# A change to a kernel

A Trainium2 kernel in Tile. Each change is traced through the code before it is run; then its result is given, and at the end why.

## The inputs

From the reference program:

~~~python
D_MODEL = 1024
BATCH = 1
SEQ = 256
DEPTH = 2
N_HEADS = 16
N_KV_HEADS = 4
HEAD_DIM = D_MODEL // N_HEADS
GROUP = N_HEADS // N_KV_HEADS
QKV_DIM = (N_HEADS + 2 * N_KV_HEADS) * HEAD_DIM
ROT_DIM = HEAD_DIM // 4
ROPE_THETA = 500000.0
MOBA_BLOCK = 256
MOBA_TOPK = 3
MOBA_QCHUNK = 16
SWA_WINDOW = 128
D_FF = 3584
N_EXPERTS = 8
TOP_K = 2
PLE_DIM = 256
LN_EPS = 1e-5
N_EVEN = (DEPTH + 1) // 2
N_ODD = DEPTH // 2
kernel_name = "moba_swa_sink_deepnorm_moe_hybrid"
_drawn_inputs = setup_inputs
def setup_inputs(seed: int = 0) -> dict:
    key = jax.random.key(seed)
    ks = jax.random.split(key, 20)
    f32 = jnp.float32
    beta = (8.0 * DEPTH) ** -0.25
    def nrm(k, shape, fan_in, scale=1.0):
        return jax.random.normal(k, shape, f32) * (scale * fan_in ** -0.5)
    x = jax.random.normal(ks[0], (BATCH, SEQ, D_MODEL), f32)
    p = jax.random.normal(ks[1], (DEPTH, BATCH, SEQ, PLE_DIM), f32)
    positions = jnp.broadcast_to(jnp.arange(SEQ, dtype=jnp.int32)[None, :], (BATCH, SEQ))
    w_qkv = nrm(ks[2], (DEPTH, D_MODEL, QKV_DIM), D_MODEL)
    w_o = nrm(ks[3], (DEPTH, N_HEADS * HEAD_DIM, D_MODEL), N_HEADS * HEAD_DIM, beta)
    ln_mix_g = 1.0 + 0.05 * jax.random.normal(ks[4], (DEPTH, D_MODEL), f32)
    ln_mix_b = 0.02 * jax.random.normal(ks[5], (DEPTH, D_MODEL), f32)
    ln_ffn_g = 1.0 + 0.05 * jax.random.normal(ks[6], (DEPTH, D_MODEL), f32)
    ln_ffn_b = 0.02 * jax.random.normal(ks[7], (DEPTH, D_MODEL), f32)
    sinks = 0.5 * jax.random.normal(ks[8], (N_ODD, N_HEADS), f32)
    w_ffn_gate = nrm(ks[9], (N_EVEN, D_MODEL, D_FF), D_MODEL)
    w_ffn_up = nrm(ks[10], (N_EVEN, D_MODEL, D_FF), D_MODEL)
    w_ffn_down = nrm(ks[11], (N_EVEN, D_FF, D_MODEL), D_FF, beta)
    w_router = nrm(ks[12], (N_ODD, D_MODEL, N_EXPERTS), D_MODEL)
    w_exp_gate = nrm(ks[13], (N_ODD, N_EXPERTS, D_MODEL, D_FF), D_MODEL)
    w_exp_up = nrm(ks[14], (N_ODD, N_EXPERTS, D_MODEL, D_FF), D_MODEL)
    w_exp_down = nrm(ks[15], (N_ODD, N_EXPERTS, D_FF, D_MODEL), D_FF, beta)
    w_ple_proj = nrm(ks[16], (DEPTH, PLE_DIM, D_MODEL), PLE_DIM, 0.5)
    w_ple_gate = nrm(ks[17], (DEPTH, D_MODEL, D_MODEL), D_MODEL)
    return {"x": x, "p": p, "positions": positions, "w_qkv": w_qkv, "w_o": w_o,
            "ln_mix_g": ln_mix_g, "ln_mix_b": ln_mix_b, "ln_ffn_g": ln_ffn_g, "ln_ffn_b": ln_ffn_b,
            "sinks": sinks, "w_ffn_gate": w_ffn_gate, "w_ffn_up": w_ffn_up, "w_ffn_down": w_ffn_down,
            "w_router": w_router, "w_exp_gate": w_exp_gate, "w_exp_up": w_exp_up, "w_exp_down": w_exp_down,
            "w_ple_proj": w_ple_proj, "w_ple_gate": w_ple_gate}
def setup_inputs(seed=0):
    import zlib
    import numpy as np
    out = dict(_drawn_inputs(seed))
    spreads = {}
    factors = {'sinks': 8.0}
    for name, (base, spread) in spreads.items():
        noise = np.random.default_rng([zlib.crc32(name.encode()), seed]).standard_normal(out[name].shape)
        drawn = base * np.exp(spread * noise) if base else spread * noise
        out[name] = __import__('jax').numpy.asarray(drawn.astype(out[name].dtype))
    for name, factor in factors.items():
        out[name] = (out[name] * factor).astype(out[name].dtype)
    return out
~~~

## The kernel

This version passes the check below.

~~~python
import math
from contextlib import ExitStack
import numpy as np
import concourse.bass as bass
import concourse.tile as tile
from concourse import mybir
from concourse._compat import with_exitstack
from concourse.masks import make_identity
F32 = mybir.dt.float32
F32R = mybir.dt.float32r
BF16 = mybir.dt.bfloat16
I32 = mybir.dt.int32
U32 = mybir.dt.uint32
AF = mybir.ActivationFunctionType
ALU = mybir.AluOpType
AX = mybir.AxisListType
PSUM = bass.MemoryType.PSUM
P = 128
D = 1024
S = 256
NT = S // P
KD = D // P
NH, NKV, DH = 16, 4, 64
NQ = NH * DH
NK = NKV * DH
QKV = NQ + 2 * NK
ROT = DH // 4
HALF = ROT // 2
THETA = 500000.0
DFF = 3584
NE = 8
PLE = 256
DEPTH = 2
EPS = 1e-5
ALPHA = (2.0 * DEPTH) ** 0.25
NEG = -1e30
CB = 512
NFC = DFF // CB
C = 128
RAW, HL = 3, 4
PIECE = 1024
@with_exitstack
def trunk(ctx: ExitStack, tc: tile.TileContext, a: dict, out: bass.AP):
    nc = tc.nc
    const = ctx.enter_context(tc.tile_pool(name="const", bufs=1))
    act = ctx.enter_context(tc.tile_pool(name="act", bufs=1))
    wraw = ctx.enter_context(tc.tile_pool(name="wraw", bufs=1))
    whl = ctx.enter_context(tc.tile_pool(name="whl", bufs=1))
    ps = ctx.enter_context(tc.tile_pool(name="ps", bufs=1, space=PSUM))
    def acc_bank(name):
        return ps.tile([P, CB], F32, tag="acc", bufs=4, name=name)
    def gu_bank(name):
        return ps.tile([P, CB], F32, tag="gu", bufs=2, name=name)
    def tr_bank(name):
        return ps.tile([P, CB], F32, tag="tr", bufs=2, name=name)
    def dram(t, offset, ap):
        return bass.AP(tensor=t.tensor, offset=t.offset + offset, ap=ap)
    rings = [(wraw, "raw", RAW, whl, "", HL)]
    turn = {"raw": 0, "hl": 0}
    def ring_slot(kind):
        n = turn[kind]
        turn[kind] += 1
        sizes = [r[:3] if kind == "raw" else r[3:] for r in rings]
        k = n % sum(z[2] for z in sizes)
        for z in sizes:
            if k < z[2]:
                return z
            k -= z[2]
    def own_ring(pool, nraw, nhl):
        rings.append((pool, "xraw", nraw, pool, "x", nhl))
        turn["raw"] = turn["hl"] = 0
    def drop_ring():
        rings.pop()
        turn["raw"] = turn["hl"] = 0
    def w_load(src, row0, nk, width, col0, cols, name, parts=1):
        pool, tag, size = ring_slot("raw")
        raw = pool.tile([P, 2048], F32, tag=tag, bufs=size, name=f"raw_{name}")
        m = nk // parts
        for i in range(parts):
            nc.sync.dma_start(
                raw[:, i * m * cols:(i + 1) * m * cols].rearrange("p (k c) -> p k c", c=cols),
                dram(src, (row0 + i * m * P) * width + col0, [[width, P], [P * width, m], [1, cols]]),
            )
        return raw, nk, cols, name
    def w_split(loaded, piece=PIECE, on=None):
        raw, nk, cols, name = loaded
        on = on or nc.vector
        pool, tag, size = ring_slot("hl")
        hi = pool.tile([P, 2048], F32R, tag=tag + "hi", bufs=size, name=f"hi_{name}")
        lo = pool.tile([P, 2048], F32R, tag=tag + "lo", bufs=size, name=f"lo_{name}")
        n = nk * cols
        for i in range(n // piece):
            cs = slice(i * piece, (i + 1) * piece)
            nc.scalar.activation(hi[:, cs], raw[:, cs], AF.Copy)
            on.tensor_tensor(lo[:, cs], raw[:, cs], hi[:, cs].bitcast(F32), op=ALU.subtract)
        return (hi[:, :n].rearrange("p (k c) -> p k c", c=cols),
                lo[:, :n].rearrange("p (k c) -> p k c", c=cols))
    def w_unit(*args, parts=1, piece=PIECE, on=None):
        return w_split(w_load(*args, parts=parts), piece, on)
    def mm3(o, xh, xl, wh, wl, start, stop):
        nc.tensor.matmul(o, xh, wh, start=start, stop=False)
        nc.tensor.matmul(o, xh, wl, start=False, stop=False)
        nc.tensor.matmul(o, xl, wh, start=False, stop=stop)
    def split_psum(hi, lo, src):
        nc.scalar.activation(hi, src, AF.Copy)
        nc.vector.tensor_tensor(lo, src, hi.bitcast(F32), op=ALU.subtract)
    x = []
    for t in range(NT):
        xt = act.tile([P, D], F32, tag=f"x{t}", name=f"x_in{t}")
        nc.sync.dma_start(xt, a["x"][0, t * P:(t + 1) * P, :])
        x.append(xt)
    ident = const.tile([P, P], F32, name="ident")
    make_identity(nc, ident)
    identb = const.tile([P, P], BF16, name="identb")
    nc.vector.tensor_copy(identb, ident)
    posi = const.tile([P, NT], I32, name="posi")
    nc.sync.dma_start(posi, a["positions"].rearrange("b (t p) -> p (b t)", p=P))
    m_own = const.tile([P, P], BF16, name="m_own")
    nc.gpsimd.memset(m_own, 0.0)
    nc.gpsimd.affine_select(m_own, m_own, pattern=[[-1, P]], compare_op=ALU.is_ge, fill=NEG,
                            base=0, channel_multiplier=1)
    m_two = []
    for i in range(DEPTH):
        m = const.tile([P, 2, P], BF16, name=f"m_two{i}")
        nc.gpsimd.memset(m, 0.0)
        if i % 2 == 1:
            nc.gpsimd.affine_select(m[:, 0, :], m[:, 0, :], pattern=[[1, P]],
                                    compare_op=ALU.is_gt, fill=NEG, base=0, channel_multiplier=-1)
        nc.gpsimd.affine_select(m[:, 1, :], m[:, 1, :], pattern=[[-1, P]],
                                compare_op=ALU.is_ge, fill=NEG, base=0, channel_multiplier=1)
        m_two.append(m)
    mhalf = const.tile([P, 1], F32, name="mhalf")
    nc.vector.memset(mhalf, -0.5)
    inv = (np.float32(1.0) / np.power(np.float32(THETA), np.arange(0, ROT, 2, dtype=np.float32) / np.float32(ROT))).astype(np.float32)
    invt = const.tile([P, NT, HALF], F32, name="invt")
    for j in range(HALF):
        nc.vector.memset(invt[:, :, j:j + 1], float(inv[j]))
    cosd = const.tile([P, NT, 2, HALF], F32, name="cosd")
    sinn = const.tile([P, NT, 2, HALF], F32, name="sinn")
    def rope_tables():
        posf = const.tile([P, NT], F32, name="posf")
        nc.vector.tensor_copy(posf, posi)
        ang = const.tile([P, NT, HALF], F32, name="ang")
        nc.vector.tensor_tensor(ang, invt, posf[:, :, None].to_broadcast([P, NT, HALF]), op=ALU.mult)
        w = [const.tile([P, NT, HALF], F32, name=f"rw{i}") for i in range(4)]
        kk, kh, kl, r = w
        magic = 12582912.0
        two_pi = 2.0 * math.pi
        def cut(v, bits):
            m, e = math.frexp(v)
            return math.ldexp(math.floor(m * 2.0 ** bits), e - bits)
        c1 = cut(two_pi, 12)
        c2 = cut(two_pi - c1, 12)
        c3 = two_pi - c1 - c2
        nc.vector.tensor_scalar(kk, ang, 1.0 / two_pi, magic, op0=ALU.mult, op1=ALU.add)
        nc.vector.tensor_scalar(kk, kk, magic, None, op0=ALU.subtract)
        nc.vector.tensor_scalar(kh, kk, 1.0 / 2048.0, magic, op0=ALU.mult, op1=ALU.add)
        nc.vector.tensor_scalar(kh, kh, magic, 2048.0, op0=ALU.subtract, op1=ALU.mult)
        nc.vector.tensor_tensor(kl, kk, kh, op=ALU.subtract)
        src = ang
        for n, cc in ((kh, c1), (kl, c1), (kh, c2), (kl, c2), (kk, c3)):
            nc.vector.scalar_tensor_tensor(r, n, -cc, src, op0=ALU.mult, op1=ALU.add)
            src = r
        lim = 3.1415925
        nc.vector.tensor_scalar(r, r, lim, -lim, op0=ALU.min, op1=ALU.max)
        nc.scalar.activation(sinn[:, :, 1, :], r, AF.Sin)
        nc.vector.tensor_scalar(sinn[:, :, 0, :], sinn[:, :, 1, :], -1.0, None, op0=ALU.mult)
        nc.vector.tensor_scalar(kk, r, -1.0, None, op0=ALU.mult)
        nc.vector.tensor_tensor(kk, kk, r, op=ALU.max)
        nc.vector.tensor_scalar(kk, kk, -1.0, math.pi / 2, op0=ALU.mult, op1=ALU.add)
        nc.scalar.activation(cosd[:, :, 0, :], kk, AF.Sin)
        nc.vector.tensor_copy(cosd[:, :, 1, :], cosd[:, :, 0, :])
    rope_tables()
    def transposed(xt, t, name):
        hi = act.tile([P, KD, P], F32R, tag="xTh", bufs=2, name=f"xTh_{name}{t}")
        lo = act.tile([P, KD, P], F32R, tag="xTl", bufs=2, name=f"xTl_{name}{t}")
        for h in range(2):
            pt = tr_bank(f"pt_{name}{t}{h}")
            for k in range(4):
                nc.tensor.transpose(pt[:, k * P:(k + 1) * P], xt[:, (4 * h + k) * P:(4 * h + k + 1) * P], ident)
            v = pt.rearrange("p (k t) -> p k t", k=4)
            split_psum(hi[:, 4 * h:4 * h + 4, :], lo[:, 4 * h:4 * h + 4, :], v)
        return hi, lo
    def ln_params(g, b, i):
        lg = act.tile([P, D], F32, tag="lng", name="lng")
        lb = act.tile([P, D], F32, tag="lnb", name="lnb")
        nc.sync.dma_start(lg, dram(g, i * D, [[0, P], [1, D]]))
        nc.sync.dma_start(lb, dram(b, i * D, [[0, P], [1, D]]))
        return lg, lb
    def layer_norm(z, lg, lb, xo, t):
        st = act.tile([P, 2, nc.vector.BN_STATS_DIM], F32, tag=f"st{t}", name="st")
        for c in range(2):
            nc.vector.bn_stats(st[:, c, :], z[:, c * CB:(c + 1) * CB])
        mv = act.tile([P, 4], F32, tag=f"mv{t}", name="mv")
        nc.vector.bn_aggr(mv[:, 0:2], st.rearrange("p a b -> p (a b)"))
        nc.vector.tensor_scalar(mv[:, 2:3], mv[:, 1:2], EPS, None, op0=ALU.add)
        nc.gpsimd.tensor_tensor(mv[:, 3:4], mv[:, 2:3], mhalf, op=ALU.pow)
        for c in range(2):
            cs = slice(c * CB, (c + 1) * CB)
            nc.vector.scalar_tensor_tensor(z[:, cs], z[:, cs], mv[:, 0:1], lg[:, cs], op0=ALU.subtract, op1=ALU.mult)
            nc.vector.scalar_tensor_tensor(xo[:, cs], z[:, cs], mv[:, 3:4], lb[:, cs], op0=ALU.mult, op1=ALU.add)
    def new_x(t, name):
        return act.tile([P, D], F32, tag=f"x{t}", name=f"{name}{t}")
    def ple_proj(i):
        pv = act.tile([P, NT, 2, P], F32, tag="z0", name=f"p{i}")
        w = act.tile([P, NT, 2, 2, P], F32R, tag="z1", name=f"pT{i}")
        nc.sync.dma_start(pv, a["p"][i, 0].rearrange("(t q) (k c) -> q t k c", t=NT, k=2))
        for t in range(NT):
            pt = tr_bank(f"plt{i}{t}")
            for k in range(2):
                nc.tensor.transpose(pt[:, k * P:(k + 1) * P], pv[:, t, k, :], ident)
            split_psum(w[:, t, 0], w[:, t, 1], pt[:, :2 * P].rearrange("p (k t) -> p k t", k=2))
        pT = [(w[:, t, 0], w[:, t, 1]) for t in range(NT)]
        src = dram(a["w_ple_proj"], i * PLE * D, [[1, 1]])
        wh, wl = w_unit(src, 0, 2, D, 0, D, f"pp{i}")
        pj = {}
        for t in range(NT):
            for c in range(2):
                b = acc_bank(f"pj{i}{t}{c}")
                for k in range(2):
                    cs = slice(c * CB, (c + 1) * CB)
                    mm3(b, pT[t][0][:, k, :], pT[t][1][:, k, :], wh[:, k, cs], wl[:, k, cs], k == 0, k == 1)
                s = act.tile([P, CB], F32, tag=f"pj{t}{c}", name=f"pj{t}{c}")
                nc.scalar.activation(s, b, AF.Copy)
                pj[t, c] = s
        return pj
    def mixer(i, x, xT):
        odd = i % 2 == 1
        with tc.tile_pool(name=f"mix{i}", bufs=1, reuse_waits="tile") as mp:
            lg, lb = ln_params(a["ln_mix_g"], a["ln_mix_b"], i)
            wq, wo = a["w_qkv"], a["w_o"]
            kT = [(mp.tile([P, 2, 2, S], F32R, name=f"kTh{h}"), mp.tile([P, 2, 2, S], F32R, name=f"kTl{h}"))
                  for h in range(2)]
            kz = [mp.tile([P, NKV, 3 * DH], F32, tag=f"kz{t}", name=f"kz{t}") for t in range(NT)]
            v = [mp.tile([P, NK], F32, tag=f"v{t}", name=f"v{t}") for t in range(NT)]
            for t in range(NT):
                nc.gpsimd.memset(kz[t], 0.0)
            if odd:
                sk = mp.tile([P, NH], F32, name="sk")
                nc.sync.dma_start(sk, dram(a["sinks"], (i // 2) * NH, [[0, P], [1, NH]]))
            def project(j):
                us = []
                for h in range(2):
                    src = dram(wq, i * D * QKV, [[1, 1]])
                    us.append(w_unit(src, h * 4 * P, 4, QKV, j * CB, CB, f"qkv{i}{j}{h}"))
                banks = []
                for t in range(NT):
                    b = gu_bank(f"qkv{i}{j}{t}")
                    for k in range(KD):
                        wh, wl = us[k // 4]
                        mm3(b, xT[t][0][:, k, :], xT[t][1][:, k, :], wh[:, k % 4, :], wl[:, k % 4, :],
                            k == 0, k == KD - 1)
                    banks.append(b)
                return banks
            def rope(xv, nh, t, name):
                tmp = mp.tile([P, 8, 2, HALF], F32, tag="rtmp", bufs=2, name="rtmp")
                r = xv[:, :, 0:ROT].rearrange("p h (a d) -> p h a d", a=2)
                for s in range(2):
                    nc.vector.tensor_tensor(
                        tmp[:, :nh, s, :], r[:, :, 1 - s, :],
                        sinn[:, t, None, s, :].to_broadcast([P, nh, HALF]), op=ALU.mult)
                for s in range(2):
                    nc.vector.tensor_tensor(
                        r[:, :, s, :], r[:, :, s, :],
                        cosd[:, t, None, s, :].to_broadcast([P, nh, HALF]), op=ALU.mult)
                nc.vector.tensor_tensor(r, r, tmp[:, :nh], op=ALU.add)
            kv = project(2)
            for t in range(NT):
                nc.vector.tensor_copy(kz[t][:, :, DH:2 * DH], kv[t][:, 0:NK].rearrange("p (g d) -> p g d", g=NKV))
                nc.scalar.activation(v[t], kv[t][:, NK:2 * NK], AF.Copy)
                rope(kz[t][:, :, DH:2 * DH], NKV, t, "k")
            for h in range(2):
                kTh, kTl = kT[h]
                for t in range(NT):
                    pt = tr_bank(f"kt{i}{h}{t}")
                    for gg in range(2):
                        for b in range(2):
                            c0 = DH if b == 0 else 0
                            nc.tensor.transpose(pt[:, (2 * gg + b) * P:(2 * gg + b + 1) * P],
                                                kz[t][:, 2 * h + gg, c0:c0 + P], ident)
                    split_psum(kTh[:, :, :, t * P:(t + 1) * P], kTl[:, :, :, t * P:(t + 1) * P],
                               pt.rearrange("p (g b t) -> p g b t", g=2, b=2))
            aTs = [(mp.tile([P, KD, P], F32R, name=f"aTh{t}"), mp.tile([P, KD, P], F32R, name=f"aTl{t}")) for t in range(NT)]
            def attend(h, t, q_bank):
                q = mp.tile([P, 8, DH], F32, tag="q", bufs=2, name="q")
                nc.scalar.activation(q.rearrange("p h d -> p (h d)"), q_bank, AF.Copy, scale=DH ** -0.5)
                rope(q, 8, t, "q")
                qTh = mp.tile([P, 4, P], F32R, tag="qTh", bufs=2, name="qTh")
                qTl = mp.tile([P, 4, P], F32R, tag="qTl", bufs=2, name="qTl")
                pt = tr_bank(f"qt{i}{h}{t}")
                for pr in range(4):
                    nc.tensor.transpose(pt[:, pr * P:(pr + 1) * P],
                                        q[:, 2 * pr:2 * pr + 2, :].rearrange("p h d -> p (h d)"), ident)
                split_psum(qTh, qTl, pt.rearrange("p (k t) -> p k t", k=4))
                nkey = (t + 1) * P
                hb = CB // nkey
                kTh, kTl = kT[h]
                PT = {}
                for bank in range(8 // hb):
                    sb = (acc_bank if h == 0 or bank >= 2 else gu_bank)(f"s{i}{h}{t}{bank}")
                    mask = m_own if t == 0 else m_two[i].rearrange("p a k -> p (a k)")
                    nc.tensor.matmul(sb, identb, mask[:, None, :].to_broadcast([P, hb, nkey]), start=True, stop=False)
                    npair = hb // 2
                    for pp in range(npair):
                        pr = bank * npair + pp
                        g = pr // 2
                        o = sb[:, pp * 2 * nkey:(pp + 1) * 2 * nkey].rearrange("p (b k) -> p b k", b=2)
                        last = pp == npair - 1
                        nc.tensor.matmul(o, qTh[:, pr, :], kTh[:, g, :, 0:nkey], start=False, stop=False)
                        nc.tensor.matmul(o, qTh[:, pr, :], kTl[:, g, :, 0:nkey], start=False, stop=False)
                        nc.tensor.matmul(o, qTl[:, pr, :], kTh[:, g, :, 0:nkey], start=False, stop=last)
                    h0 = h * 8 + bank * hb
                    s3 = sb.rearrange("p (h k) -> p h k", h=hb)
                    sm = mp.tile([P, 3, 4], F32, tag="sm", bufs=4, name="sm")
                    nm, su, rs = sm[:, 0, :hb], sm[:, 1, :hb], sm[:, 2, :hb]
                    nc.vector.tensor_reduce(nm, s3, axis=AX.X, op=ALU.max, negate=True)
                    if odd:
                        es = mp.tile([P, 4], F32, tag="es", bufs=4, name="es")
                        nc.vector.scalar_tensor_tensor(nm, sk[:, h0:h0 + hb], -1.0, nm, op0=ALU.mult, op1=ALU.min)
                        nc.vector.tensor_tensor(es[:, :hb], sk[:, h0:h0 + hb], nm, op=ALU.add)
                        nc.scalar.activation(es[:, :hb], es[:, :hb], AF.Exp)
                    pm = mp.tile([P, CB], F32, tag="pm", bufs=2, name="pm")
                    for hh in range(hb):
                        nc.scalar.activation(pm[:, hh * nkey:(hh + 1) * nkey], s3[:, hh, :], AF.Exp,
                                             bias=nm[:, hh:hh + 1], accum_out=su[:, hh:hh + 1])
                    if odd:
                        nc.vector.tensor_tensor(su, su, es[:, :hb], op=ALU.add)
                    nc.vector.reciprocal(rs, su)
                    for hh in range(hb):
                        nc.vector.tensor_scalar(pm[:, hh * nkey:(hh + 1) * nkey], pm[:, hh * nkey:(hh + 1) * nkey],
                                                rs[:, hh:hh + 1], None, op0=ALU.mult)
                    pt = tr_bank(f"pt{i}{h}{t}{bank}")
                    for b in range(4):
                        nc.tensor.transpose(pt[:, b * P:(b + 1) * P], pm[:, b * P:(b + 1) * P], ident)
                    pT = mp.tile([P, 4, P], F32, tag="pT", bufs=4, name="pT")
                    (nc.scalar.copy if bank % 2 else nc.vector.tensor_copy)(pT.rearrange("p b t -> p (b t)"), pt)
                    PT[bank] = pT
                ob = tr_bank(f"o{i}{h}{t}")
                for pr in range(4):
                    for kt in range(t + 1):
                        for b in range(2):
                            hl = 2 * pr + b
                            bank, hh = hl // hb, hl % hb
                            g = (h * 8 + hl) // 4
                            nc.tensor.matmul(ob[b * DH:(b + 1) * DH, pr * P:(pr + 1) * P],
                                             v[kt][:, g * DH:(g + 1) * DH], PT[bank][:, hh * (t + 1) + kt, :],
                                             start=kt == 0, stop=kt == t)
                split_psum(aTs[t][0][:, 4 * h:4 * h + 4, :], aTs[t][1][:, 4 * h:4 * h + 4, :],
                           ob.rearrange("p (k t) -> p k t", k=4))
            for h in range(2):
                qb = project(h)
                for t in range(NT):
                    attend(h, t, qb[t])
            pj = ple_proj(i)
            ob = {}
            src = dram(wo, i * D * D, [[1, 1]])
            us = {(h, c): w_unit(src, h * 4 * P, 4, D, c * CB, CB, f"wo{i}{h}{c}", on=nc.gpsimd) for h in range(2) for c in range(2)}
            for t in range(NT):
                for c in range(2):
                    ob[t, c] = acc_bank(f"ob{i}{t}{c}")
                for h in range(2):
                    for c in range(2):
                        wh, wl = us[h, c]
                        for k in range(4):
                            mm3(ob[t, c], aTs[t][0][:, 4 * h + k, :], aTs[t][1][:, 4 * h + k, :],
                                wh[:, k, :], wl[:, k, :], h == 0 and k == 0, h == 1 and k == 3)
            xo = []
            for t in range(NT):
                z = act.tile([P, D], F32, tag=f"z{t}", name=f"z{t}")
                for c in range(2):
                    cs = slice(c * CB, (c + 1) * CB)
                    nc.vector.scalar_tensor_tensor(z[:, cs], x[t][:, cs], ALPHA, ob[t, c], op0=ALU.mult, op1=ALU.add)
                xn = new_x(t, "xm")
                layer_norm(z, lg, lb, xn, t)
                xo.append(xn)
        return xo, pj
    def buffers(fp):
        return {k: [fp.tile([P, CB], F32, name=f"{k}{n}") for n in range(2)] for k in ("sg", "h")}
    def gate_up(hb, wg, wu, off, f, toks, name, by_token=False, on=None):
        us = {}
        for m, w in (("g", wg), ("u", wu)):
            src = dram(w, off, [[1, 1]])
            us[m] = [w_unit(src, h * 4 * P, 4, DFF, f * CB, CB, f"{m}{name}{f}{h}", on=on) for h in range(2)]
        order = [(m, n) for m in "gu" for n in range(len(toks))]
        if by_token:
            order.sort(key=lambda v: v[1])
        sg, hs = {}, {}
        for m, n in order:
            xh, xl = toks[n]
            b = gu_bank(f"{m}{name}{f}{n}")
            for k in range(KD):
                wh, wl = us[m][k // 4]
                mm3(b, xh[:, k, :], xl[:, k, :], wh[:, k % 4, :], wl[:, k % 4, :], k == 0, k == KD - 1)
            if m == "g":
                sg[n] = hb["sg"][(f + n) % 2]
                nc.scalar.activation(sg[n], b, AF.Silu)
            else:
                hs[n] = hb["h"][(f + n) % 2]
                nc.vector.tensor_tensor(hs[n], b, sg[n], op=ALU.mult)
        return hs
    def h_parts(fp, hv, name, bufs=2):
        pt = tr_bank(f"ht{name}")
        for j in range(4):
            nc.tensor.transpose(pt[:, j * P:(j + 1) * P], hv[:, j * P:(j + 1) * P], ident)
        return h_split(fp, pt, bufs)
    def h_gathered(fp, hs, pe, name, bufs=2):
        pt = tr_bank(f"hg{name}")
        for j in range(4):
            for t in range(NT):
                nc.tensor.matmul(pt[:, j * P:(j + 1) * P], hs[t][:, j * P:(j + 1) * P], pe[t].bitcast(F32),
                                 start=t == 0, stop=t == NT - 1)
        return h_split(fp, pt, bufs)
    def h_split(fp, pt, bufs):
        hh = fp.tile([P, 4, P], F32R, tag="hTh", bufs=bufs, name="hTh")
        hl = fp.tile([P, 4, P], F32R, tag="hTl", bufs=bufs, name="hTl")
        split_psum(hh, hl, pt.rearrange("p (k t) -> p k t", k=4))
        return hh, hl
    def down_units(wd, off, f, name, by_col=False):
        src = dram(wd, off, [[1, 1]])
        if by_col:
            return [w_unit(src, f * CB, 4, D, c * CB, CB, f"d{name}{f}{c}") for c in range(2)]
        return [w_unit(src, f * CB + h * 2 * P, 2, D, 0, D, f"d{name}{f}{h}") for h in range(2)]
    def down(ob, parts, us, f, by_col=False):
        hh, hl = parts
        steps = [(k, c) for k in range(4) for c in range(2)]
        if by_col:
            steps.sort(key=lambda v: v[1])
        for k, c in steps:
            cs = slice(c * CB, (c + 1) * CB)
            if by_col:
                wh, wl = (v[:, k, :] for v in us[c])
            else:
                wh, wl = (v[:, k % 2, cs] for v in us[k // 2])
            mm3(ob[c], hh[:, k, :], hl[:, k, :], wh, wl, f == 0 and k == 0, f == NFC - 1 and k == 3)
    def residual(x, ob, t):
        z = act.tile([P, D], F32, tag=f"z{t}", name=f"z{t}")
        for c in range(2):
            cs = slice(c * CB, (c + 1) * CB)
            nc.vector.scalar_tensor_tensor(z[:, cs], x[t][:, cs], ALPHA, ob[c], op0=ALU.mult, op1=ALU.add)
        return z
    def dense_ffn(i, x, xT):
        j = i // 2
        off = j * D * DFF
        lg, lb = ln_params(a["ln_ffn_g"], a["ln_ffn_b"], i)
        with tc.tile_pool(name=f"ffn{i}", bufs=1, reuse_waits="tile") as fp:
            own_ring(fp, 1, 2)
            hb = buffers(fp)
            ob = [[acc_bank(f"fo{i}{t}{c}") for c in range(2)] for t in range(NT)]
            prev = None
            for f in range(NFC):
                hs = gate_up(hb, a["w_ffn_gate"], a["w_ffn_up"], off, f, xT, f"f{i}", f in (0, NFC - 1))
                if prev is not None:
                    us = down_units(a["w_ffn_down"], off, f - 1, f"f{i}")
                    for t in range(NT):
                        down(ob[t], prev[t], us, f - 1)
                prev = [h_parts(fp, hs[t], f"{i}{f}{t}", 3) for t in range(NT)]
            us = down_units(a["w_ffn_down"], off, NFC - 1, f"f{i}")
            xo = []
            for t in range(NT):
                down(ob[t], prev[t], us, NFC - 1)
                z = residual(x, ob[t], t)
                xn = new_x(t, "xf")
                layer_norm(z, lg, lb, xn, t)
                xo.append(xn)
            drop_ring()
        return xo
    iota1 = const.tile([P, C], F32, name="iota1")
    nc.gpsimd.iota(iota1, pattern=[[1, C]], base=1, channel_multiplier=0, allow_small_or_imprecise_dtypes=True)
    iota8 = const.tile([P, NE], F32, name="iota8")
    nc.gpsimd.iota(iota8, pattern=[[1, NE]], base=0, channel_multiplier=0, allow_small_or_imprecise_dtypes=True)
    before = const.tile([P, P], BF16, name="before")
    nc.gpsimd.memset(before, 1.0)
    nc.gpsimd.affine_select(before, before, pattern=[[1, P]], compare_op=ALU.is_gt, fill=0.0,
                            base=0, channel_multiplier=-1)
    ones = const.tile([P, P], BF16, name="ones")
    nc.gpsimd.memset(ones, 1.0)
    def router_parts(j):
        wr = const.tile([P, KD, NE], F32, name="wr")
        nc.sync.dma_start(wr, a["w_router"][j].rearrange("(k p) e -> p k e", p=P))
        wrh = const.tile([P, KD, NE], F32R, name="wrh")
        wrl = const.tile([P, KD, NE], F32R, name="wrl")
        nc.scalar.activation(wrh, wr, AF.Copy)
        nc.vector.tensor_tensor(wrl, wr, wrh.bitcast(F32), op=ALU.subtract)
        return wrh, wrl
    def route(i, xT, rp, wrh, wrl):
        j = i // 2
        gates, pos1, selb = [], [], []
        pl = tr_bank("rl")
        for k in range(KD):
            for t in range(NT):
                o = pl[:NE, t * P:(t + 1) * P]
                nc.tensor.matmul(o, wrh[:, k, :], xT[t][0][:, k, :], start=k == 0 and t == 0, stop=False)
                nc.tensor.matmul(o, wrl[:, k, :], xT[t][0][:, k, :], start=False, stop=False)
                nc.tensor.matmul(o, wrh[:, k, :], xT[t][1][:, k, :], start=False, stop=k == KD - 1 and t == 1)
        lT = rp.tile([NE, NT * P], F32, name="lT")
        nc.vector.tensor_copy(lT, pl[:NE, :NT * P])
        pq = tr_bank("rt")
        for t in range(NT):
            nc.tensor.transpose(pq[:, t * P:t * P + NE], lT[:, t * P:(t + 1) * P], ident[:NE, :NE])
        for t in range(NT):
            lgt = rp.tile([P, NE], F32, name=f"lgt{t}")
            nc.vector.tensor_copy(lgt, pq[:, t * P:t * P + NE])
            mx = rp.tile([P, 8], F32, name=f"mx{t}")
            ix = rp.tile([P, 8], U32, name=f"ix{t}")
            nc.vector.max_with_indices(out_max=mx, out_indices=ix, in_=lgt)
            ixf = rp.tile([P, 2], F32, name=f"ixf{t}")
            nc.vector.tensor_copy(ixf, ix[:, 0:2])
            w = rp.tile([P, 4], F32, name=f"w{t}")
            nc.vector.tensor_tensor(w[:, 0:1], mx[:, 1:2], mx[:, 0:1], op=ALU.subtract)
            nc.scalar.activation(w[:, 1:2], w[:, 0:1], AF.Exp)
            nc.vector.tensor_scalar(w[:, 0:1], w[:, 1:2], 1.0, None, op0=ALU.add)
            nc.vector.reciprocal(w[:, 2:3], w[:, 0:1])
            nc.vector.tensor_tensor(w[:, 3:4], w[:, 1:2], w[:, 2:3], op=ALU.mult)
            oh = rp.tile([P, 2, NE], F32, name=f"oh{t}")
            for s in range(2):
                nc.vector.tensor_scalar(oh[:, s, :], iota8, ixf[:, s:s + 1], None, op0=ALU.is_equal)
            sb = rp.tile([P, NE], BF16, name=f"sb{t}")
            nc.vector.tensor_tensor(sb, oh[:, 0, :], oh[:, 1, :], op=ALU.add)
            g = rp.tile([P, NE], F32, name=f"g{t}")
            nc.vector.tensor_scalar(g, oh[:, 0, :], w[:, 2:3], None, op0=ALU.mult)
            nc.vector.scalar_tensor_tensor(g, oh[:, 1, :], w[:, 3:4], g, op0=ALU.mult, op1=ALU.add)
            gates.append(g)
            selb.append(sb)
            pp = tr_bank(f"pp{t}")
            nc.tensor.matmul(pp[:, :NE], before, sb, start=True, stop=t == 0)
            if t == 1:
                nc.tensor.matmul(pp[:, :NE], ones, selb[0], start=False, stop=True)
            p1 = rp.tile([P, NE], F32, name=f"p1{t}")
            nc.vector.scalar_tensor_tensor(p1, pp[:, :NE], 1.0, sb, op0=ALU.add, op1=ALU.mult)
            pos1.append(p1)
        pc = tr_bank("cnt")
        for t in range(NT):
            nc.tensor.matmul(pc[:, :NE], ones, selb[t], start=t == 0, stop=t == NT - 1)
        most = rp.tile([P, 1], F32, name="most")
        nc.vector.tensor_reduce(most, pc[:, :NE], axis=AX.X, op=ALU.max)
        mosti = rp.tile([P, 1], I32, name="mosti")
        nc.vector.tensor_copy(mosti, most)
        return gates, pos1, mosti
    def first_chunk(i, xT, hb):
        off = (i // 2) * NE * D * DFF
        return gate_up(hb, a["w_exp_gate"], a["w_exp_up"], off, 0, xT, "e0", True)
    def moe(i, x, xT, router):
        j = i // 2
        y = [act.tile([P, D], F32, tag=f"z{t}", name=f"y{t}") for t in range(NT)]
        with tc.tile_pool(name=f"route{i}", bufs=1, reuse_waits="tile") as rp:
            own_ring(rp, 2, 1)
            gates, pos1, most = route(i, xT, rp, *router)
            xs = []
            for t in range(NT):
                nc.scalar.mul(y[t], x[t], ALPHA)
                hi = rp.tile([P, D], F32R, name=f"xhi{t}")
                lo = rp.tile([P, D], F32R, name=f"xlo{t}")
                nc.scalar.activation(hi, x[t], AF.Copy)
                nc.vector.tensor_tensor(lo, x[t], hi.bitcast(F32), op=ALU.subtract)
                xs.append((hi, lo))
            hb = {}
            for t, n in enumerate(("sg", "h")):
                b = act.tile([P, 2, CB], F32, tag=f"x{t}", name=n)
                hb[n] = [b[:, 0, :], b[:, 1, :]]
            first = first_chunk(i, xT, hb)
            def gather(fp, e, p1):
                pe = []
                for t in range(NT):
                    q = fp.tile([P, C], F32R, tag=f"pe{t}", bufs=2, name=f"pe{t}")
                    nc.vector.tensor_scalar(q, iota1, p1[t][:, e:e + 1], None, op0=ALU.is_equal)
                    pe.append(q)
                out2 = []
                for s in range(2):
                    g = act.tile([P, KD, P], F32R, tag=("xTh", "xTl")[s], bufs=2, name=f"xe{s}_{e}")
                    for h in range(2):
                        pg = tr_bank(f"pg{e}{s}{h}")
                        for k in range(4):
                            ks = slice((4 * h + k) * P, (4 * h + k + 1) * P)
                            for t in range(NT):
                                nc.tensor.matmul(pg[:, k * C:(k + 1) * C], xs[t][s][:, ks], pe[t],
                                                 start=t == 0, stop=t == NT - 1)
                        dst = g[:, 4 * h:4 * h + 4, :].rearrange("p k t -> p (k t)")
                        if s == 0:
                            nc.scalar.activation(dst, pg, AF.Copy)
                        else:
                            nc.vector.tensor_copy(dst, pg)
                    out2.append(g)
                pt = tr_bank(f"ppt{e}")
                for t in range(NT):
                    nc.tensor.transpose(pt[:, t * P:(t + 1) * P], pe[t].bitcast(F32), ident)
                peT = fp.tile([P, NT, P], F32R, tag="peT", bufs=2, name="peT")
                nc.scalar.activation(peT.rearrange("p a b -> p (a b)"), pt[:, :NT * P], AF.Copy)
                return out2[0], out2[1], peT, pe
            def scatter(fp, e, ob, peT):
                for c in range(2):
                    oh = fp.tile([P, CB], F32R, tag="oh", bufs=1, name="oh")
                    ol = fp.tile([P, CB], F32R, tag="ol", bufs=1, name="ol")
                    split_psum(oh, ol, ob[c])
                    for t in range(NT):
                        sp = tr_bank(f"sp{e}{c}{t}")
                        nc.tensor.matmul(sp, peT[:, t, :], oh, start=True, stop=False)
                        nc.tensor.matmul(sp, peT[:, t, :], ol, start=False, stop=True)
                        cs = slice(c * CB, (c + 1) * CB)
                        nc.vector.scalar_tensor_tensor(y[t][:, cs], sp, gates[t][:, e:e + 1], y[t][:, cs],
                                                       op0=ALU.mult, op1=ALU.add)
            def experts(fp, p1, name, first=None, lean=False):
                got = {0: gather(fp, 0, p1)}
                prev = None
                pend = None
                def finish(prev):
                    pe, pf, parts, ob = prev
                    end = (pe, pf) == (NE - 1, NFC - 1)
                    us = down_units(a["w_exp_down"], (j * NE + pe) * D * DFF, pf, f"{name}{pe}", end)
                    down(ob, parts, us, pf, end)
                    return (pe, ob) if pf == NFC - 1 else None
                for e in range(NE):
                    xh, xl = got[e][:2]
                    off = (j * NE + e) * D * DFF
                    ob = [acc_bank(f"eo{name}{e}{c}") for c in range(2)]
                    for f in range(NFC):
                        ready = first if e == 0 and f == 0 else None
                        if ready is None:
                            hs = gate_up(hb, a["w_exp_gate"], a["w_exp_up"], off, f, [(xh, xl)], f"{name}{e}",
                                         on=nc.gpsimd if first is not None and e == 0 and f == 1 else None)
                        if pend is not None:
                            scatter(fp, pend[0], pend[1], got[pend[0]][2])
                            pend = None
                        if prev is not None:
                            pend = finish(prev)
                        if ready is None:
                            parts = h_parts(fp, hs[0], f"{name}{e}{f}", 1 if lean else 2)
                        else:
                            parts = h_gathered(fp, ready, got[e][3], f"{name}{e}{f}")
                        prev = (e, f, parts, ob)
                        if f == 3 and e + 1 < NE:
                            got[e + 1] = gather(fp, e + 1, p1)
                pend = finish(prev)
                scatter(fp, pend[0], pend[1], got[pend[0]][2])
            with tc.tile_pool(name=f"moe{i}", bufs=1, reuse_waits="tile") as fp:
                lg, lb = ln_params(a["ln_ffn_g"], a["ln_ffn_b"], i)
                experts(fp, pos1, "e", first)
            kept = rings[:]
            drop_ring()
            loads = ple_gate_loads(i)
            us = [w_split(next(loads))]
            ahead = [next(loads) for _ in range(2)]
            with tc.If(nc.values_load(most[0:1, 0:1], min_val=0, max_val=S) > C):
                with tc.tile_pool(name=f"more{i}", bufs=1) as fp:
                    rings[:] = [kept[1]]
                    turn["raw"] = turn["hl"] = 0
                    pos2 = []
                    for t in range(NT):
                        q = fp.tile([P, NE], F32, name=f"pos2{t}")
                        nc.vector.tensor_scalar(q, pos1[t], float(C), None, op0=ALU.subtract)
                        pos2.append(q)
                    experts(fp, pos2, "m", lean=True)
                    rings[:] = kept[:1]
                    turn["raw"] = turn["hl"] = 0
            xo = []
            for t in range(NT):
                xn = new_x(t, "xf")
                layer_norm(y[t], lg, lb, xn, t)
                xo.append(xn)
            us += [w_split(w, on=g) for w, g in zip(ahead + list(loads), (nc.vector, nc.gpsimd, nc.vector))]
        return xo, us
    def ple_gate_loads(i):
        src = dram(a["w_ple_gate"], i * D * D, [[1, 1]])
        for c in range(2):
            for h in range(2):
                yield w_load(src, h * 4 * P, 4, D, c * CB, CB, f"pg{i}{c}{h}")
    def ple(i, x, xT, pj, us, emit):
        for t in range(NT):
            for c in range(2):
                cs = slice(c * CB, (c + 1) * CB)
                b = acc_bank(f"pg{i}{t}{c}")
                for k in range(KD):
                    wh, wl = us[2 * c + k // 4]
                    mm3(b, xT[t][0][:, k, :], xT[t][1][:, k, :], wh[:, k % 4, :], wl[:, k % 4, :], k == 0, k == KD - 1)
                s = act.tile([P, CB], F32, tag=f"z{t}", name="sig")
                nc.scalar.activation(s, b, AF.Sigmoid)
                nc.vector.tensor_tensor(s, s, pj[t, c], op=ALU.mult)
                nc.vector.tensor_tensor(x[t][:, cs], s, x[t][:, cs], op=ALU.add)
                if emit:
                    nc.sync.dma_start(out[0, t * P:(t + 1) * P, cs], x[t][:, cs])
    xT = [transposed(x[t], t, "a") for t in range(NT)]
    for i in range(DEPTH):
        last = i == DEPTH - 1
        if i % 2:
            router = router_parts(i // 2)
        x, pj = mixer(i, x, xT)
        xT = [transposed(x[t], t, f"b{i}") for t in range(NT)]
        if i % 2 == 0:
            x = dense_ffn(i, x, xT)
            us = [w_split(w) for w in ple_gate_loads(i)]
        else:
            x, us = moe(i, x, xT, router)
        xT = [transposed(x[t], t, f"c{i}") for t in range(NT)]
        ple(i, x, xT, pj, us, last)
        if not last:
            xT = [transposed(x[t], t, f"d{i}") for t in range(NT)]
_INS = ["x", "p", "positions", "w_qkv", "w_o", "ln_mix_g", "ln_mix_b", "ln_ffn_g", "ln_ffn_b", "sinks",
        "w_ffn_gate", "w_ffn_up", "w_ffn_down", "w_router", "w_exp_gate", "w_exp_up", "w_exp_down",
        "w_ple_proj", "w_ple_gate"]
def kernel(**inputs):
    import concourse.bacc as _bacc
    from concourse.bass_utils import run_bass_kernel_spmd as _run
    nc = _bacc.Bacc("TRN2", target_bir_lowering=False, num_devices=1)
    arrays, aps = {}, {}
    for name in _INS:
        v = np.ascontiguousarray(inputs[name])
        arrays[f"in_{name}_dram"] = v
        aps[name] = nc.dram_tensor(f"in_{name}_dram", v.shape, mybir.dt.from_np(v.dtype), kind="ExternalInput").ap()
    out = nc.dram_tensor("out_0_dram", (1, S, D), F32, kind="ExternalOutput").ap()
    with tile.TileContext(nc) as tc:
        trunk(tc, aps, out)
    r = _run(nc, [arrays], core_ids=[0])
    return r.results[0]["out_0_dram"]
~~~

## The check

Each version is built for the chip and then run in the instruction-level simulator with its race detector on. The run must end, and the outputs must be finite and agree with the reference within bounds. A version can fail by a data race, a semaphore race, a deadlock, NaN or inf, wrong values, a read of memory that it has not written, or a refusal by the build. The simulator fills memory that was never written with NaN and refuses most reads of bytes that still belong to an earlier tile. Tile gives a tile its slot at its first write; tiles of one tag take their slots in the order in which the code first writes them, while other ready work may be reordered; a deadlock over slots is found when the kernel is built.

## Change 1, to the kernel above

~~~diff
--- before.py
+++ after.py
@@ -39,6 +39,9 @@
 C = 128
 RAW, HL = 3, 4
 PIECE = 1024
+PJ_AT = (0, 1)
+WO_ON = ()
+E1_ON = True
 @with_exitstack
 def trunk(ctx: ExitStack, tc: tile.TileContext, a: dict, out: bass.AP):
     nc = tc.nc
@@ -201,7 +204,7 @@
             nc.vector.scalar_tensor_tensor(xo[:, cs], z[:, cs], mv[:, 3:4], lb[:, cs], op0=ALU.mult, op1=ALU.add)
     def new_x(t, name):
         return act.tile([P, D], F32, tag=f"x{t}", name=f"{name}{t}")
-    def ple_proj(i):
+    def ple_operands(i):
         pv = act.tile([P, NT, 2, P], F32, tag="z0", name=f"p{i}")
         w = act.tile([P, NT, 2, 2, P], F32R, tag="z1", name=f"pT{i}")
         nc.sync.dma_start(pv, a["p"][i, 0].rearrange("(t q) (k c) -> q t k c", t=NT, k=2))
@@ -210,9 +213,9 @@
             for k in range(2):
                 nc.tensor.transpose(pt[:, k * P:(k + 1) * P], pv[:, t, k, :], ident)
             split_psum(w[:, t, 0], w[:, t, 1], pt[:, :2 * P].rearrange("p (k t) -> p k t", k=2))
-        pT = [(w[:, t, 0], w[:, t, 1]) for t in range(NT)]
-        src = dram(a["w_ple_proj"], i * PLE * D, [[1, 1]])
-        wh, wl = w_unit(src, 0, 2, D, 0, D, f"pp{i}")
+        return [(w[:, t, 0], w[:, t, 1]) for t in range(NT)]
+    def ple_proj(i, pT, unit):
+        wh, wl = unit
         pj = {}
         for t in range(NT):
             for c in range(2):
@@ -265,6 +268,7 @@
                         cosd[:, t, None, s, :].to_broadcast([P, nh, HALF]), op=ALU.mult)
                 nc.vector.tensor_tensor(r, r, tmp[:, :nh], op=ALU.add)
             kv = project(2)
+            pT = ple_operands(i)
             for t in range(NT):
                 nc.vector.tensor_copy(kz[t][:, :, DH:2 * DH], kv[t][:, 0:NK].rearrange("p (g d) -> p g d", g=NKV))
                 nc.scalar.activation(v[t], kv[t][:, NK:2 * NK], AF.Copy)
@@ -351,14 +355,21 @@
                 qb = project(h)
                 for t in range(NT):
                     attend(h, t, qb[t])
-            pj = ple_proj(i)
             ob = {}
             src = dram(wo, i * D * D, [[1, 1]])
-            us = {(h, c): w_unit(src, h * 4 * P, 4, D, c * CB, CB, f"wo{i}{h}{c}", on=nc.gpsimd) for h in range(2) for c in range(2)}
+            us = {}
+            for h in range(2):
+                if h == 1:
+                    pp = w_unit(dram(a["w_ple_proj"], i * PLE * D, [[1, 1]]), 0, 2, D, 0, D, f"pp{i}")
+                for c in range(2):
+                    us[h, c] = w_unit(src, h * 4 * P, 4, D, c * CB, CB, f"wo{i}{h}{c}",
+                                      on=nc.gpsimd if (h, c) in WO_ON else None)
             for t in range(NT):
                 for c in range(2):
                     ob[t, c] = acc_bank(f"ob{i}{t}{c}")
                 for h in range(2):
+                    if (t, h) == PJ_AT:
+                        pj = ple_proj(i, pT, pp)
                     for c in range(2):
                         wh, wl = us[h, c]
                         for k in range(4):
@@ -616,7 +627,7 @@
                         ready = first if e == 0 and f == 0 else None
                         if ready is None:
                             hs = gate_up(hb, a["w_exp_gate"], a["w_exp_up"], off, f, [(xh, xl)], f"{name}{e}",
-                                         on=nc.gpsimd if first is not None and e == 0 and f == 1 else None)
+                                         on=nc.gpsimd if E1_ON and first is not None and e == 0 and f == 1 else None)
                         if pend is not None:
                             scatter(fp, pend[0], pend[1], got[pend[0]][2])
                             pend = None
~~~

### Trace

1. Hunks in order.
 - Constants: `PJ_AT = (0, 1)`, `WO_ON = ()`, `E1_ON = True`.
 - `ple_proj` is split. `ple_operands(i)` fills `pv` (tag `z0`) by a DMA and `w` (tag `z1`) through `tr` banks. `ple_proj(i, pT, unit)` takes a ready weight unit and uses `acc` banks and tags `pj{t}{c}`.
 - `pT = ple_operands(i)` now follows `kv = project(2)`.
 - The output projection: unit order becomes wo00, wo01, pp, wo10, wo11 on tags `raw`, `hi`, `lo`. The lo subtraction moves from GpSimd to Vector. `ple_proj` runs inside the t loop at (0, 1), between two halves of `ob[0, c]`.
 - `E1_ON and ...` in `experts`.

2. Names. Does anything shadow `pT` or `pp`? `attend` assigns `pT` and uses `pp` as a loop variable, but it is a nested function, so both are local to it. The mixer's `pT` is bound before the projection. `pp` is bound at `if h == 1:` in the unit loop, which ends before `pj = ple_proj(i, pT, pp)`. That call happens exactly once, at t=0, h=1, so `return xo, pj` finds a value.

3. `E1_ON` is True, so `on=` evaluates as before. Nothing moves in the expert layer.

4. Tag `z0`/`z1` lifetimes. Could the early `pv` and `w` overwrite something live? In layer 0 they are the first tiles of those tags. In layer 1 the previous holders are the `sig` tiles of `ple(0)`, last read by the Vector add into `x[t]`, all earlier in the code and needing nothing from the mixer. Sizes: `pv` is 2*2*128*4 = 2048 bytes per partition and `w` is 4096; the tag already holds `z` of 4096. No growth.

5. Next holder of the tags: `z = act.tile([P, D], F32, tag=f"z{t}"...)` after the ob loops. z0 needs the `pv` transposes finished, which happened near the kv projection. z1 needs `w` released, meaning all `ple_proj` matmuls. Those precede it in the code and do not read z. Between `ple_operands` and that point no other line of the mixer takes `z0` or `z1`: `attend`, `rope` and `project` use mp tags. So `pT` views stay valid until read.

6. PSUM at the moved operands. `kv` holds both `gu` banks while `ple_operands` takes two `tr` banks, `plt0` and `plt1`. Each receives two 128-column transposes and is drained by `split_psum`. The following `kt` banks take the same tag in code order. Neither `plt` tile waits on `kv`, and the reads of `kv` need no tr bank, so there is no cycle.

7. The `acc` tag, four banks. First writes at the end of the mixer: ob00, ob01, pj00, pj01, pj10, pj11, ob10, ob11. At t=0, h=0 the matmuls of c=0 and c=1 write ob00 and ob01 with `start` only at k=0, and they remain open. `ple_proj` then needs four banks with two left: pj00 and pj01 take these, `nc.scalar.activation(s, b, AF.Copy)` drains each, and pj10 and pj11 take the freed ones. After the last drain two are free for ob10 and ob11. Peak is four.

8. Does the open ob00 group suffer from the pj groups starting in between? The Trainium skill's PSUM page says a `first_mm` matmul clears written-bits over the 2 KiB bank it addresses, and only that bank. Each tile here is [128, 512] F32 = 2048 bytes, one whole bank, and pj tiles hold other banks than ob00 and ob01. The h=1 matmuls of ob00 carry start False and still find their bits set, so they add.

9. The `hi`/`lo` ring, `HL = 4`. In the mixer `rings` has only its base entry, so every unit takes tags `hi` and `lo` with 4 slots. Five units are now asked for: wo00, wo01, pp, wo10 fill the four, and wo11 is the fifth. Before the change, pp came first and its reads were traced before wo11. Now the reads of pp stand after the split of wo11 in the code. Question: can wo11 ever get a slot?

10. Followed by hand. The first write of wo11's hi, `nc.scalar.activation(hi[:, cs], raw[:, cs], AF.Copy)`, needs one released tile among the four. wo00 and wo01 are read again at t=1, h=0, so they are held. wo10 is held for h=1. pp is released after pj11's last matmul. What do the pj matmuls need?
 - pT: written long before.
 - pp: slot three, split already.
 - The `acc` order: ob00 and ob01 must be first written, which needs wo00 and wo01, both present.
 - Two rotating banks: drained by ScalarE copies that do not depend on wo11.
 
 None reads wo11. Only the `hi`-tag first write is held in order; the pj work is other ready work and may be scheduled ahead of it. pp frees its hi and lo, wo11 takes them, then `ob[0, 1]` at h=1 completes.

11. Would the answer differ if wo11 had to take wo00's slot specifically? Then wo00 needs ob10 at t=1, ob10 needs an `acc` bank, and that cycle would need checking against a fixed rotation. Tile allocates from a free pool, so a particular slot is not demanded and pp's serves. With pj at (0, 1), pp dies before either wo00 or wo11 is needed elsewhere, which keeps the chain open.

12. The ScalarE queue is the place where step 10 could still close badly: wo11's Copy sits before the pj drains in code, and a queue is strict FIFO on that engine. The queue follows the schedule, in which an instruction without a slot is not yet placed, so the drains go first. The lo tile is symmetrical: its Vector subtraction follows hi.

13. The `raw` ring, 3 slots: wo00, wo01, pp, then wo10 reuses a slot after a split, and wo11 likewise. A raw tile is freed by its own ScalarE and Vector reads, which for the first three need only available hl slots. wo11's raw may sit loaded until step 10 frees its hi; nothing of the mixer's remaining loads waits behind it.

14. Engine legality. `on=nc.gpsimd if (h, c) in WO_ON else None` always gives None, hence `on or nc.vector`. The operands are SBUF F32 and an F32R output; inputs `raw` and `hi` both start at partition 0, so the Vector page's warning about inputs in different quadrants does not apply. The pp unit: nk=2, cols=1024, n=2048, two pieces of 1024, views `wh[:, k, cs]` for k 0..1. Matches `[P, 2048]`.

15. Values. ob[t, c] still adds h=0 and h=1 over eight k tiles; pj still sums k=0, 1 with the same views. The `pj{t}{c}` tiles of layer 0 were last read in `ple(0)`, ahead of layer 1's writes. Arithmetic order inside each group is unchanged.

16. Weighing. No lifetime overlaps, no bank is shared, no operand is unwritten. The riskiest new access is the fifth hl unit, wo11, whose slot depends on later-coded reads of pp; `if (t, h) == PJ_AT:` with (0, 1) closes it, since those reads need only wo00, wo01 and pp. The leftover risk is a slot deadlock at build if reordering past that write were refused. The forecast is a pass.

Verdict before the run: it passes the check (chance of passing: 79 in 100).

### Result

The version passed the check.

## Why change 1 passed

A near version deadlocked:

~~~text
DeadlockException: Deadlock detected!
Tile lng_1092 (needed by I-1094, InstDMACopy from kernel.py::189) is waiting for a slot of tag 'lng' (without tag= or offset=, a tile's tag is its name) of pool 'act' (bufs=1); all of that tag's slots are held by lng_184.
Tile lnb_1093 (needed by I-1095, InstDMACopy from kernel.py::190) is waiting for a slot of tag 'lnb' (without tag= or offset=, a tile's tag is its name) of pool 'act' (bufs=1); all of that tag's slots are held by lnb_185.
[cut]
~~~

From that version to this one (the hunks that bear on the fault; 4 others are left out):

~~~diff
--- before.py
+++ after.py
@@ -213,7 +214,7 @@
                 nc.tensor.transpose(pt[:, k * P:(k + 1) * P], pv[:, t, k, :], ident)
             split_psum(w[:, t, 0], w[:, t, 1], pt[:, :2 * P].rearrange("p (k t) -> p k t", k=2))
-        pT = [(w[:, t, 0], w[:, t, 1]) for t in range(NT)]
-        src = dram(a["w_ple_proj"], i * PLE * D, [[1, 1]])
-        wh, wl = w_unit(src, 0, 2, D, 0, D, f"pp{i}")
+        return [(w[:, t, 0], w[:, t, 1]) for t in range(NT)]
+    def ple_proj(i, pT, unit):
+        wh, wl = unit
         pj = {}
         for t in range(NT):
@@ -356,5 +358,11 @@
             ob = {}
             src = dram(wo, i * D * D, [[1, 1]])
-            us = {(h, c): w_unit(src, h * 4 * P, 4, D, c * CB, CB, f"wo{i}{h}{c}", on=nc.gpsimd if (h, c) in WO_ON else None) for h in range(2) for c in range(2)}
+            us = {}
+            for h in range(2):
+                if h == 1:
+                    pp = w_unit(dram(a["w_ple_proj"], i * PLE * D, [[1, 1]]), 0, 2, D, 0, D, f"pp{i}")
+                for c in range(2):
+                    us[h, c] = w_unit(src, h * 4 * P, 4, D, c * CB, CB, f"wo{i}{h}{c}",
+                                      on=nc.gpsimd if (h, c) in WO_ON else None)
             for t in range(NT):
                 for c in range(2):
@@ -362,5 +370,5 @@
                 for h in range(2):
                     if (t, h) == PJ_AT:
-                        pj = ple_proj(i)
+                        pj = ple_proj(i, pT, pp)
                     for c in range(2):
                         wh, wl = us[h, c]
~~~

The place most likely to break is the `hi`/`lo` ring of `HL = 4` slots, because five units, all read in the output projection's t loop, now ask for its slots. `pp = w_unit(...)` stands under `if h == 1:`, so the order is wo00, wo01, pp, wo10, wo11. When wo11 needs a slot, pp frees one: its readers at `(t, h) == PJ_AT` need only `pT`, pp and `acc` banks left beside ob00 and ob01, and those rotate through ScalarE copies.

The near version built all four wo units first and called `w_unit` for pp inside `ple_proj(i)` at `(t, h) == PJ_AT`; its value there is not printed and is taken to be (0, 1) as here. There pp is the fifth unit. Its slot could only come from a wo unit, yet all four are read again at t=1. Those matmuls write ob10 and ob11, whose `acc` banks come after the four pj banks in first-write order, and the pj banks need pp. That is a cycle.

The message names `lng` and `lnb`, not this ring, and the rest is cut. Likely they are the downstream end: `lng_184` is held because the mixer's `layer_norm` never ran, so the next `ln_params` waits. Of the deciding rules, that one tag's tiles take their slots in the code order of their first writes is among the stated Tile rules; that a slot is freed only after its tile's last access, for these units a read, is not printed.

The trace in hindsight. The forecast was right. Steps 9 and 10 decided it: they found the fifth unit on four slots and showed that pp's readers need nothing from wo11. Step 7's count of `acc` banks, ob00 and ob01 plus two rotating, holds at four.

One detail of step 5 is false: `project` takes no mp tag, since its units come from the `wraw` and `whl` rings and its banks from `gu`. The step's conclusion stands, because none of these is `z0` or `z1`. 

Step 12 rested on a guess about the scheduler, that "an instruction without a slot is not yet placed", which no printed line shows. The result settles that doubt for this build, and with it the leftover slot-deadlock risk of step 16. It also settles that the early `pv` and `w` in tags `z0` and `z1` do no harm in the simulator. Chip behaviour was not run.

To carry over. When a change moves a weight unit's load or its readers within a ring, count the units live at the ring's last request and check that one of them can be fully read without the waiting unit or any bank queued behind it.
